# A change to a kernel

A Trainium2 kernel in raw Bass for eight cores. Each change is traced through the code before it is run; then its result is given, and at the end why.

## The inputs

From the reference program:

~~~python
D_MODEL = 1024
BATCH = 8
SEQ = 8192
DEPTH = 1
N_META = 16
BLOCK = 128
PAD = BLOCK - N_META
HG_HEADS = 4
HG_K = 128
HG_V = 128
HG_KW = HG_HEADS * HG_K
HG_VW = HG_HEADS * HG_V
SUB = 16
ATT_HEADS = 8
ATT_KV_HEADS = 2
HEAD_DIM = 64
ATT_QW = ATT_HEADS * HEAD_DIM
ATT_KVW = ATT_KV_HEADS * HEAD_DIM
WINDOW = 128
ROPE_THETA = 10000.0
N_BRANCH = 2
D_FF = ((-(-8 * D_MODEL // 3) + 255) // 256) * 256
EPS = 1e-5
ALPHA = (2.0 * DEPTH) ** 0.25
BETA = (8.0 * DEPTH) ** -0.25
SPLIT_SIZES = (HG_KW, HG_KW, HG_VW, HG_VW, ATT_QW, ATT_KVW, ATT_KVW, N_BRANCH * D_MODEL)
IN_W = sum(SPLIT_SIZES)
kernel_name = "hgrn2_swa_sink_hybrid_deepnorm"
def setup_inputs(seed: int = 0) -> dict:
    key = jax.random.key(seed)
    ks = jax.random.split(key, 18)
    f32 = jnp.float32
    nrm = lambda k, shape, s: jax.random.normal(k, shape, f32) * s
    return {
        "x": nrm(ks[0], (BATCH, SEQ, D_MODEL), 1.0),
        "meta_tokens": nrm(ks[1], (N_META, D_MODEL), 1.0),
        "ln_emb_g": 1.0 + nrm(ks[2], (D_MODEL,), 0.02),
        "ln_emb_b": nrm(ks[3], (D_MODEL,), 0.02),
        "w_in": nrm(ks[4], (DEPTH, D_MODEL, IN_W), D_MODEL ** -0.5),
        "hg_lower_bounds": nrm(ks[5], (DEPTH + 1, HG_KW), 0.1),
        "hg_norm_g": 1.0 + nrm(ks[6], (DEPTH, HG_V), 0.02),
        "attn_sinks": nrm(ks[7], (DEPTH, ATT_HEADS), 0.5),
        "w_branch_hg": nrm(ks[8], (DEPTH, HG_VW, D_MODEL), HG_VW ** -0.5),
        "w_branch_attn": nrm(ks[9], (DEPTH, ATT_QW, D_MODEL), ATT_QW ** -0.5),
        "w_out": nrm(ks[10], (DEPTH, D_MODEL, D_MODEL), BETA * D_MODEL ** -0.5),
        "ln1_g": 1.0 + nrm(ks[11], (DEPTH, D_MODEL), 0.02),
        "ln1_b": nrm(ks[12], (DEPTH, D_MODEL), 0.02),
        "w_ffn_in": nrm(ks[13], (DEPTH, D_MODEL, 2 * D_FF), D_MODEL ** -0.5),
        "w_ffn_out": nrm(ks[14], (DEPTH, D_FF, D_MODEL), BETA * D_FF ** -0.5),
        "ln2_g": 1.0 + nrm(ks[15], (DEPTH, D_MODEL), 0.02),
        "ln2_b": nrm(ks[16], (DEPTH, D_MODEL), 0.02),
    }
~~~

## The kernel

This version passes the check below. Parts that the changes do not touch are left out, as marked.

~~~python
import math
import numpy as np
import concourse.bass as bass
import concourse.mybir as mybir
from concourse.bass_utils import run_bass_kernel_spmd
F32 = mybir.dt.float32
BF16 = mybir.dt.bfloat16
U32 = mybir.dt.uint32
AF = mybir.ActivationFunctionType
ALU = mybir.AluOpType
D = 1024
SEQ = 8192
NTILES = SEQ // 128 + 1
# ... lines 14 to 17 left out
EPS = 1e-5
# ... lines 19 to 22 left out
NT = SEQ // 128
NG = NT // 4
# ... lines 25 to 31 left out
P_S5 = (0, 1, 1, 1)
# ... lines 33 to 44 left out
        self.htc, self.hbf, self.mA = s("act_hT"), s("act_hbf"), s("act_meta")
# ... lines 46 to 49 left out
        self.aset = s("act_setup")
# ... lines 51 to 53 left out
        self.dset, self.mD, self.dl = s("dve_setup"), s("dve_meta"), s("dve_ln_step")
# ... lines 55 to 68 left out
        self.hs = [s("d_hs%d" % i) for i in range(4)]
# ... lines 70 to 73 left out
        self.ogT, self.wq, self.rt = s("d_ogT"), s("d_wq"), s("d_rt")
# ... lines 75 to 79 left out
        self.qs, self.xbh, self.wbs = s("d_qs"), s("d_xbh"), s("d_wbs")
        self.gemb, self.meta, self.hgc = s("d_gemb"), s("d_meta"), s("d_hgc_am")
        self.snk, self.sl = s("d_snk"), s("d_sl")
        self.lg, self.lb = s("d_last_gate"), s("d_last_branch")
        self.tm0 = s("d_meta_transposes")
# ... lines 85 to 104 left out
def x_buf(t):
    g, s = (t - 1) // 4, (t - 1) % 4
    return (s, g + 1) if g < 2 else (s % 2, 2 * g - 1 + s // 2)
def build():
# ... lines 109 to 125 left out
    w_o = din("w_o", [128, 8 * 1024])
# ... lines 127 to 129 left out
    sinks = din("sinks", [1, 1024])
# ... lines 131 to 137 left out
    h_d = dint("h_scr", [NTILES * 128, D], F32)
    r_d = dint("r_scr", [NTILES * 128, D], F32)
    wqf_d = dint("wqf_bf", [4, 128, 2048], BF16)
# ... lines 141 to 143 left out
    rows = lambda d, t: d[t * 128:(t + 1) * 128, :]
# ... lines 145 to 151 left out
    Gemb, Bemb = sb("Gemb", [128, D], F32), sb("Bemb", [128, D], F32)
    xA = sb.many("xA", [128, D], F32, 2)
    hbf = sb.many("hbf", [128, D], BF16, 2)
# ... lines 155 to 176 left out
    ktok = sb.many("ktok", [128, 4, 128], BF16, 2)
# ... lines 178 to 190 left out
    EX = sb.many("EX", [128, 2, 512], BF16, 2)
    EY = sb.many("EY", [128, 2, 512], BF16, 2)
    rd = sb("rd", [128, 512], F32)
    wq = sb("wq", [128, 2048], BF16)
# ... lines 195 to 200 left out
    m12 = sb("m12", [128, 1024], F32)
    mT = sb("mT", [128, 8, 512], BF16)
    xB = sb("xB", [128, D], F32)
    wo = sb("wo", [128, 8, 1024], BF16)
# ... lines 205 to 210 stand in the diff
    wgl = [wg[0][:], wg[1][:], wq[:], kd[0][:].rearrange("p a b c -> p (a b c)"), wg[0][:], wg[1][:], wq[:], wg[0][:]]
    qd0 = qd[0][:].rearrange("p a b c -> p (a b c)")
    wbl = [wb[0][:], wb[1][:], qd0[:, 0:1024], qd0[:, 1024:2048], wb[0][:], wb[1][:], wb[0][:], wb[1][:]]
    sb = Place(nc, shared_end)
    G1, B1 = sb("G1", [128, D], F32), sb("B1", [128, D], F32)
    h1 = sb.many("h1", [128, D], F32, 3)
    h1b = sb.many("h1b", [128, D], BF16, 8)
# ... lines 218 to 225 left out
    zb = sb.many("zb", [128, D], F32, 2)
    G2, B2 = sb("G2", [128, D], F32), sb("B2", [128, D], F32)
    hr = sb.many("hr", [128, D], F32, 3)
# ... lines 229 to 232 left out
    S = Sems(nc)
    gs = lambda t: ((t - 1) // 4, (t - 1) % 4)
    p_s1 = lambda t: P_S1[min((t - 1) // 4, 2)][(t - 1) % 4]
    n_ln = lambda t: 1 if t == 1 else t + 1
    N_LN1 = NT + 1
    half = lambda t, i: t[:, i * 512:(i + 1) * 512]
    C_AKV, C_QF, C_AQ, C_V, C_HG = 0, (1, 2, 3, 4), 5, 6, 7
    C_G, C_O, C_FF = 8, 32, 40
# ... lines 241 to 243 left out
    n_ln1 = lambda p: N_LN1 + p + 1
    tile1 = lambda p: 8 * (p // 8) + 1 + turn[p % 8]
    NU = 4 * NJ
    meta_rows = slice(M0, M1)
    wide = [flat(hT[k]).bitcast(F32) for k in (1, 2)]
# ... lines 249 to 254 stand in the diff
        return E[:, g, h * 256:(h + 1) * 256]
    def tensor(e):
        def mm8(o, left, right):
# ... lines 258 to 260 left out
        def wait_cast(a, b):
            for i in range(max(a, b - 4), b):
                e.wait_ge(S.cv[i % 4], cast_n(i))
        def transposes(t):
            g, s = gs(t)
            e.wait_ge(S.hbf, t)
# ... lines 267 to 270 left out
            for c in range(8):
                i = e.matmul(pair(2)[:, c * 128:(c + 1) * 128], hbf[t % 2][:, c * 128:(c + 1) * 128], ident,
                             start=True, stop=True)
            i.then_inc(S.tr, 1)
        def meta_kv():
            wait_cast(C_AKV, C_AKV + 1)
            e.wait_ge(S.tm0, 16)
            mm8(ps[M0:M1, 7, 0:256], lambda c: hTm[:, c, :], lambda c: wakv[:, c, :]).then_inc(S.mp, 1)
        def meta_f(h):
            wait_cast(C_QF[h], C_QF[h] + 1)
            if h == 1:
                e.wait_ge(S.mD, 3)
            elif h > 1:
# ... lines 284 to 286 left out
        def meta_state():
# ... lines 288 to 290 left out
            e.wait_ge(S.tm0, 48)
            e.wait_ge(S.mA, 18)
            for h in range(4):
                i = e.matmul(ps[:, 6, h * 128:(h + 1) * 128], ktok[0][M0:M1, h, :],
                             vb[0][M0:M1, h * 128:(h + 1) * 128], start=True, stop=True)
            i.then_inc(S.mp, 1)
        def qf(g, h):
            w = wq0[h] if g == 0 else wq
            if g == 0:
                wait_cast(C_QF[h], C_QF[h] + 1)
            else:
                e.wait_ge(S.wq, 16 * (4 * (g - 1) + h + 1))
# ... lines 303 to 326 left out
        def fA(t):
            g, s = gs(t)
            e.wait_ge(S.dd, 4 * g + 4)
            e.wait_ge(S.mD if t == 1 else S.ta, 16 if t == 1 else t - 1)
# ... lines 331 to 418 left out
        def s5(t, p):
            g, s = gs(t)
            if t == 1:
                wait_cast(C_O, C_O + 8)
# ... lines 423 to 496 left out
        for G in range(1, NG):
# ... lines 498 to 610 left out
        def last_gate(c, p):
            sem, n = ((S.wg[0], 4 * g + 1), (S.wg[1], 4 * g + 1), (S.wq, 4 * g + 1), (S.lg, 1), (S.wg[0], 4 * g + 2),
# ... lines 613 to 679 left out
        for E in range(NE):
            for s in range(4):
                e.wait_ge(S.hA[s], 32 * (E + 1))
            for j in range(NJ):
# ... lines 684 to 691 left out
                elif E > 0:
# ... lines 693 to 707 left out
            for i8 in range(8):
# ... lines 709 to 714 left out
                elif i8 > 3:
# ... lines 716 to 725 left out
    def scalar(e):
        act = e.activation
        v3 = lambda a: a.rearrange("p (c t) -> p c t", c=8)
        def cast_h(t):
            e.wait_ge(S.hn, n_ln(t))
            if t in (9, 10):
                e.wait_ge(S.tr, t - 2)
            elif t > 10:
                g, s = gs(t - 2)
# ... lines 735 to 741 stand in the diff
            e.copy(out=hT[g][:, :, s * 128:(s + 1) * 128], in_=v3(pair(2))).then_inc(S.htc, 1)
        def ex(t):
            a = 256 if t == 1 else 0
# ... lines 745 to 749 left out
            act(out=EX[t % 2][:, :, a:512], in_=ps[:, 4:6, a:512], func=AF.Exp, scale=0.125).then_inc(S.ex, 1)
        def ey(t):
            e.wait_ge(S.fy, t)
            if t > 1:
                act(out=EY[t % 2][0:M1, :, :], in_=ps[0:M1, 4:6, :], func=AF.Exp, scale=0.125).then_inc(S.ey, 1)
            else:
                act(out=EY[1][0:M1, :, 0:256], in_=ps[0:M1, 4:6, 0:256], func=AF.Exp, scale=0.125)
                act(out=EY[1][M0:M1, :, 256:512], in_=ps[M0:M1, 4:6, 256:512], func=AF.Exp, scale=0.125).then_inc(S.ey, 1)
        def vb_thg(t):
# ... lines 759 to 762 left out
            elif t == 2:
                e.wait_ge(S.mp, 7)
            e.copy(out=vb[t % 2][:], in_=bank(P_VHG[s], 0)).then_inc(S.vb, 1)
# ... lines 766 to 777 left out
        def state(t):
            if t <= NT:
# ... lines 780 to 782 left out
                e.copy(out=Rbf[t % 2][:], in_=Tst[:]).then_inc(S.rbf, 1)
# ... lines 784 to 791 left out
        def mix(t, p):
            if t == 1:
                e.wait_ge(S.bsc, 8)
            elif 2 < t < NT - 6:
                e.wait_ge(S.rs[t % 2], 16 * ((t - 1) // 2))
            elif t == NT - 7:
                e.wait_ge(S.rs[1], 8 * (NT - 8))
            if t == NT - 6:
                e.wait_ge(S.br, 8 * (NG - 1))
                e.wait_ge(S.gk, 16 * (NG - 1))
            if t == NT:
                e.wait_ge(S.mt, 8 * NG)
            if t % 2 == 0 and t < NT - 6:
                e.wait_ge(S.mt, 8 * ((t - 1) // 4) + 8)
            o = mix_buf(t)
            e.wait_ge(S.s5, t)
            act(out=o, in_=pair(p), func=AF.Copy, scale=0.5 / ALPHA).then_inc(S.mx, 1)
# ... lines 809 to 818 left out
        def decays(g, h):
# ... lines 820 to 823 left out
            act(out=einv[:], in_=lnb[h % 2][:], func=AF.Exp, scale=-1.0, bias=cln[:, h:h + 1]).then_inc(S.ei, 1)
            act(out=lnb[h % 2][:], in_=lnb[h % 2][:], func=AF.Exp, bias=clp[:, h:h + 1]).then_inc(S.eb, 1)
        def denominators(t):
# ... lines 827 to 831 left out
            act(out=rd[:], in_=rd[:], func=AF.Exp, scale=-1.0).then_inc(S.rd, 1)
        def values(t):
            s = gs(t)[1]
            e.wait_ge(S.s1, t)
            v = bank(p_s1(t), 1)
            e.copy(out=va[t % NQT][:], in_=v[:, 128:256])
            e.copy(out=vy[0:64, t % NQT, :], in_=v[64:128, 128:256]).then_inc(S.va, 1)
        e.preload_act_table_set(SET_T)
        e.wait_ge(S.dset, 5)
        act(out=cC2[:], in_=cC2[:], func=AF.Tanh, scale=0.5).then_inc(S.aset, 1)
        e.preload_act_table_set(SET_L)
        e.wait_ge(S.dset, 6)
        act(out=c1m[:], in_=c1m[:], func=AF.Ln).then_inc(S.aset, 1)
# ... lines 845 to 866 stand in the diff
            e.preload_act_table_set(SET_T)
            if k == 0:
                cast_h(5)
# ... lines 870 to 883 left out
            if k:
                values(1)
                values(2)
# ... lines 887 to 889 left out
            for h in (k, k + 1):
                e.wait_ge(S.mD, 4 + h % 2 + 3 * k)
                act(out=mei[:, m(h)], in_=mlb[:, m(h)], func=AF.Exp, scale=-1.0, bias=cln[:, h:h + 1]).then_inc(S.mA, 1)
                act(out=mlb[:, m(h)], in_=mlb[:, m(h)], func=AF.Exp, bias=clp[:, h:h + 1]).then_inc(S.mA, 1)
# ... lines 894 to 896 left out
        values(3)
        copy_hT(8)
        values(4)
        e.wait_ge(S.mp, 6)
        e.copy(out=vb[0][M0:M1, :], in_=ps[M0:M1, 7, :]).then_inc(S.mA, 1)
        e.preload_act_table_set(SET_T)
        state(1)
        def first_h1(p):
            e.wait_ge(S.hn, n_ln1(p))
            if p == 0:
                e.wait_ge(S.dd, NT)
                e.wait_ge(S.s1, NT)
            e.copy(out=h1b[turn[p]][:], in_=h1[p % 3][:]).then_inc(S.h1b, 1)
        for G in range(NG):
            g = G - 1
            gates, nxt, norm = G > 0, G + 1 < NG, G + 2 < NG
            for s in range(4):
                t = 4 * G + s + 1
                ex(t)
                if s == 0 and G > 1:
                    mix(t - 5, P_S5[3])
                vb_thg(t)
                ey(t)
                if gates:
                    if s == 3:
                        mix(t - 7, P_S5[0])
# ... lines 923 to 927 left out
                if gates and s < 3:
                    c = (1, 4, 6)[s]
                    gate(g, c, P_G[c])
                if norm:
                    if s == 3:
# ... lines 933 to 964 stand in the diff
            gate(g, c, (0, 1, 0, 2, 3, 2, 3, 2)[c])
            if c == 0:
                first_h1(6)
            elif c == 3:
                first_h1(7)
        for k in range(4):
            mix(NT - 3 + k, k)
# ... lines 972 to 979 left out
        def cast_h1(E, p):
            k = turn[p % 8]
            e.wait_ge(S.hn, n_ln1(p))
            e.wait_ge(S.hA[k % 4], 32 * (E + 1))
            e.copy(out=h1b[k][:], in_=h1[p % 3][:]).then_inc(S.h1b, 1)
# ... lines 985 to 988 left out
        for E in range(NE):
            for j in range(NJ):
# ... lines 991 to 994 left out
                e.copy(out=tA[J % 2][:], in_=Q(J, 1)).then_inc(S.cpa, 1)
# ... lines 996 to 998 left out
                e.copy(out=tC[J % 2][:], in_=Q(J, 2)).then_inc(S.cpc, 1)
                e.wait_ge(S.pr, 7 * J + 3)
                e.copy(out=tB[J % 2][:], in_=Q(J, 0)).then_inc(S.cpb, 1)
# ... lines 1002 to 1012 left out
    def vector(e):
        tt, stt, ts = e.tensor_tensor, e.scalar_tensor_tensor, e.tensor_scalar
        v4 = lambda a: a.rearrange("p (j t) -> p j t", t=128)
        def ln_stats(n, b, G, r=slice(0, 128), eps=EPS):
            k = n % 2
            if n > 2:
                e.wait_ge(S.pw, n - 2)
            e.bn_stats(out=st6[k][r, 0, :], in_=b[r, 0:512])
            e.bn_stats(out=st6[k][r, 1, :], in_=b[r, 512:1024]).then_inc(S.dl, 1)
            e.wait_ge(S.dl, 3 * n - 2)
            e.bn_aggr(out=mv[k][r, :], in_=st6[k][r].rearrange("p a b -> p (a b)")).then_inc(S.dl, 1)
            e.wait_ge(S.dl, 3 * n - 1)
            ts(out=rs[k][r, :], in0=mv[k][r, 1:2], scalar1=eps, scalar2=None, op0=ALU.add).then_inc(S.ve, 1)
        def ln_centre(n, b, G, r=slice(0, 128)):
            k = n % 2
            stt(out=b[r, :], in0=b[r, :], scalar=mv[k][r, 0:1], in1=G[r, :], op0=ALU.subtract, op1=ALU.mult).then_inc(S.dl, 1)
        def ln_scale(n, b, B, r=slice(0, 128)):
            k = n % 2
            e.wait_ge(S.pw, n)
            e.wait_ge(S.dl, 3 * n)
            stt(out=b[r, :], in0=b[r, :], scalar=rs[k][r, 0:1], in1=B[r, :], op0=ALU.mult, op1=ALU.add).then_inc(S.hn, 1)
        def ln0_stats(t):
            k, n = x_buf(t)
# ... lines 1036 to 1047 stand in the diff
            e.wait_ge(S.ha[p % 3], 16 * (p // 3 + 1))
            ln_stats(n_ln1(p), h1[p % 3], G1, eps=EPS / (ALPHA * ALPHA))
        def ln1_c(p):
            ln_centre(n_ln1(p), h1[p % 3], G1)
        def ln1_s(p):
            ln_scale(n_ln1(p), h1[p % 3], B1)
# ... lines 1054 to 1062 left out
        def mask_A(t):
# ... lines 1064 to 1066 left out
            elif t == 2:
                e.wait_ge(S.mD, 17)
# ... lines 1069 to 1078 left out
        def decay_state(t):
            if t > NT:
                return
            if t == 1:
                e.wait_ge(S.mD, 16)
# ... lines 1084 to 1132 left out
        def attend(t):
            g, s = gs(t)
            e.wait_ge(S.rd, t)
            if t == 5:
                e.wait_ge(S.hs[3], 32)
                e.wait_ge(S.hbf, 8)
# ... lines 1139 to 1152 left out
        def rope(t):
            e.wait_ge(S.va, t)
            e.wait_ge(S.rt, 16 * t)
            if t > 1:
                e.wait_ge(S.qk, t - 1)
            else:
                e.wait_ge(S.mD, 2)
            rope_mults(pair(p_s1(t))[:, 0:640], 10, slice(0, 128)).then_inc(S.rp, 1)
        def merge(g, c, p):
# ... lines 1162 to 1164 left out
            if n > 0:
                e.wait_ge(S.mt, n)
                if c == 0 and 0 < g < NG - 1:
                    e.wait_ge(S.rs[0], 32 * g)
            else:
                e.wait_ge(S.aset, 8)
                e.wait_ge(S.dset, 12)
# ... lines 1172 to 1176 left out
        fill(ident, 1.0).then_inc(S.dset, 1)
        fill(rm[:], 1.0)
        fill(onesm[:], 0.0).then_inc(S.dset, 1)
        e.wait_ge(S.dset, 2)
# ... lines 1181 to 1184 left out
        for b in [vy, vz] + A_sb + [EX[1]] + EY[0:1]:
            fill(flat2(b), 0.0)
        fill(flat2(EY[1]), 0.0).then_inc(S.dset, 1)
        e.wait_ge(S.hgc, 32)
        ts(out=lbw[:, 8:9], in0=lbw[:, 8:9], scalar1=0.5, scalar2=None, op0=ALU.mult).then_inc(S.dset, 1)
        tt(out=cC2[:], in0=lbw[:, 0:4], in1=lbw[:, 4:8], op=ALU.subtract).then_inc(S.dset, 1)
        e.wait_ge(S.aset, 1)
        ts(out=c1m[:], in0=cC2[:], scalar1=0.5, scalar2=0.5, op0=ALU.mult, op1=ALU.add).then_inc(S.dset, 1)
        e.wait_ge(S.aset, 2)
        ts(out=cln[:], in0=c1m[:], scalar1=64.0, scalar2=None, op0=ALU.mult).then_inc(S.dset, 1)
        ts(out=clp[:], in0=c1m[:], scalar1=-64.0, scalar2=None, op0=ALU.mult).then_inc(S.dset, 1)
        ts(out=cC2[:], in0=cC2[:], scalar1=-0.25, scalar2=0.25, op0=ALU.mult, op1=ALU.add).then_inc(S.dset, 1)
# ... lines 1197 to 1210 stand in the diff
        e.wait_ge(S.mD, 1)
        tt(out=qkr[0][meta_rows, 0:128], in0=t1[meta_rows, 0:128], in1=t2[meta_rows, 0:128], op=ALU.add).then_inc(S.mD, 1)
        e.wait_ge(S.dset, 3)
        vm = ps[meta_rows, 7, 128:256].unsqueeze(1)
        e.tensor_copy(out=vz[0:N_META, :, :], in_=vm.to_broadcast([N_META, 2, 128]))
        e.tensor_copy(out=vy[meta_rows, :, :], in_=vm.to_broadcast([N_META, NQT, 128])).then_inc(S.mD, 1)
        ln0_a(6)
        ln0_b(6)
        m = lambda h: slice(16 * h, 16 * h + 16)
        def meta_scan(h):
            e.wait_ge(S.mA, 4 + h % 2 + 8 * (h // 2))
            e.tensor_tensor_scan(out=mlb[:, m(h)], data0=rm[:, 0:16], data1=mlb[:, m(h)], initial=0.0, op0=ALU.mult,
                                 op1=ALU.add).then_inc(S.mD, 1)
        def meta_k(h):
            e.wait_ge(S.mA, 7 + 2 * (h % 2) + 8 * (h // 2))
            stt(out=kdm[:, h, M0:M1], in0=mth[:, m(h)], scalar=-1.0, in1=mei[:, m(h)], op0=ALU.add,
                op1=ALU.mult).then_inc(S.mD, 1)
            ts(out=Dm[:, h:h + 1], in0=mlb[:, 16 * h + 15:16 * h + 16], scalar1=cie[:, h:h + 1], scalar2=None,
               op0=ALU.mult).then_inc(S.mD, 1)
        q_swish(0, 0)
        q_swish(0, 1)
# ... lines 1232 to 1242 stand in the diff
        for h in range(2, 4):
            meta_scan(h)
            scan(0, h)
        e.wait_ge(S.aset, 8)
        slo = EX[0][64:65, :, :].rearrange("p g q -> p (g q)")
        tt(out=slo, in0=snk[64:65, :], in1=slo, op=ALU.subtract).then_inc(S.dset, 1)
        rope(1)
# ... lines 1250 to 1259 stand in the diff
        rope(4)
        e.wait_ge(S.tm0, 32)
        e.tensor_copy(out=qkT[:, :, 3:5, 128:144],
                      in_=kTm[:].unsqueeze(1).to_broadcast([128, NQT, 2, 16])).then_inc(S.mk, 1)
        e.wait_ge(S.mp, 7)
        e.tensor_copy(out=Tst[:].rearrange("p h v -> p (h v)"), in_=ps[:, 6, :]).then_inc(S.mD, 1)
        decay_state(1)
        e.wait_ge(S.tm0, 48)
        fill(flat2(A_sb[0]), 0.0).then_inc(S.mD, 1)
        for G in range(NG):
            g = G - 1
            gates, nxt, norm = G > 0, G + 1 < NG, G + 2 < NG
            for s in range(4):
                t = 4 * G + s + 1
                if gates and s == 3:
                    merge(g, 7, P_B[7])
                mask_A(t)
# ... lines 1277 to 1298 stand in the diff
                    merge(g, (0, 3, 5)[s], P_B[(0, 3, 5)[s]])
                if nxt:
                    scan(G + 1, s)
# ... lines 1302 to 1311 stand in the diff
                        q_decay(G + 1, s)
                        rope(t + 4)
                    else:
                        rope(t + 4)
                        q_decay(G + 1, s)
        g = NG - 1
        for c in range(8):
            merge(g, c, (2, 3, 1, 0, 1, 0, 1, 3)[c])
            if c == 1:
                ln1_a(7)
                ln1_c(7)
            elif c == 2:
                ln1_s(7)
# ... lines 1325 to 1343 left out
        for E in range(NE):
            for j in range(NJ):
# ... lines 1346 to 1350 left out
                if E == 0 and j == 11:
                    e.wait_ge(S.gk, 16 * NG)
# ... lines 1353 to 1377 left out
                elif part == 2:
                    ln1_s(p)
            if E + 1 < NE:
                p = 8 * E + 14
                ln1_a(p)
                ln1_c(p)
                ln1_s(p)
            for i8 in range(8):
# ... lines 1386 to 1403 left out
                if E + 1 < NE:
                    p = 8 * E + 15
                    if i8 == 0:
                        ln1_a(p)
                        ln1_c(p)
                    if i8 in (1, 3, 5, 6):
                        half_sums(E + 1, (1, 3, 5, 6).index(i8))
                    if i8 == 2:
                        ln1_s(p)
                if i8 < 7 or E + 1 == NE:
                    ln2_s(i)
    def gpsimd(e):
        tt = e.tensor_tensor
        def power(n):
            e.wait_ge(S.ve, n)
            if n == 1:
                e.wait_ge(S.dset, 1)
            tt(out=rs[n % 2][:], in0=rs[n % 2][:], in1=cneg[:, 0:1], op=ALU.pow).then_inc(S.pw, 1)
        def cast(i, dst, src):
            if i > 3:
                e.wait_ge(S.cv[i % 4], 16 * (i // 4))
            e.dma_start(out=dst, in_=src).then_inc(S.cv[i % 4], 16)
        def cast_qf(h):
            cast(C_QF[h], wq0[h][:], w_qf[h])
        def cast_gate(c):
# ... lines 1429 to 1434 stand in the diff
                e.wait_ge(S.dset, 4)
                e.wait_ge(S.qf, 4)
                e.wait_ge(S.qs, 64)
            for k in range(2):
                e.tensor_scalar(out=mT[:, 4 * k + h, :], in0=xB[:, 512 * k:512 * k + 512], scalar1=lbw[:, 8:9],
                                scalar2=None, op0=ALU.mult).then_inc(S.bsc, 1)
        def select(E, h, p1, older, sem):
# ... lines 1442 to 1445 left out
            if sem is not None:
                i.then_inc(sem, 1)
        def mask_x(t):
            e.wait_ge(S.ex, t)
            if t > 1:
                select(EX[t % 2], 0, 128, True, None)
            select(EX[t % 2], 1, 128, False, S.sx)
        def mask_y(t):
            e.wait_ge(S.ey, t)
            if t > 1:
                select(EY[t % 2], 1, 64, True, None)
            select(EY[t % 2], 0, M1, False, S.sy)
# ... lines 1458 to 1468 left out
        def rotate(t):
# ... lines 1470 to 1472 left out
            elif t == 2:
                e.wait_ge(S.tm0, 32)
# ... lines 1475 to 1483 left out
        def cast_ffn(j, k):
            if k == 0:
                cast(C_FF + 3 * j, wfi_d[j, :, :, 640:896], w_fi[j, :, :, 256:512])
            else:
                cast(C_FF + 3 * j + k, wfo_d[j, k * 64 - 64:k * 64, :], w_fo[j, k * 64 - 64:k * 64, :])
        def add_mix(p):
            t = tile1(p)
            e.wait_ge(S.hl[p % 3], 16 * (p // 3 + 1))
            if p % 8 == 0:
                for k in range(2):
                    e.wait_ge(S.rs[k], 8 * (p + 8))
            e.dma_start(out=h1[p % 3][:], in_=rows(r_d, t), accum_op=ALU.add).then_inc(S.ha[p % 3], 16)
        e.wait_ge(S.dset, 1)
# ... lines 1497 to 1503 left out
        cast(C_AKV, flat(wakv), w_akv)
        power(1)
        cast_qf(0)
        power(2)
        cast_qf(1)
        power(3)
        cast_qf(2)
        power(4)
        power(5)
        cast_qf(3)
        power(6)
        cast(C_AQ, flat(waq), w_aq)
        power(7)
# ... lines 1517 to 1525 stand in the diff
            g = G - 1
            gates, nxt, norm = G > 0, G + 1 < NG, G + 2 < NG
            for s in range(4):
# ... lines 1529 to 1548 stand in the diff
                    for k in ((0,), (1, 2))[s % 2]:
                        cast_ffn(u // 4, k)
# ... lines 1551 to 1578 stand in the diff
                power(n_ln1(7))
            elif c in (3, 5):
                add_mix(8 + c // 4)
        add_mix(10)
        def gated(J):
# ... lines 1584 to 1587 left out
            if J == 11:
                e.wait_ge(S.gk, 16 * NG)
# ... lines 1590 to 1598 left out
        for E in range(NE):
            for j in range(NJ):
# ... lines 1601 to 1609 left out
                elif E > 0:
                    power2(8 * E - 1)
                p, part = step(E, j - 1)
                if part == 0:
                    power(n_ln1(p))
                if E + 1 < NE and j in (9, 12, 15, 18, 21):
                    add_mix(8 * E + 11 + (j - 9) // 3)
            gated(J)
            if E + 1 < NE:
                power(n_ln1(8 * E + 14))
            for i8 in range(8):
# ... lines 1621 to 1623 left out
                if E + 1 < NE and i8 == 0:
                    power(n_ln1(8 * E + 15))
                if E + 2 < NE and 3 < i8 < 7:
                    add_mix(8 * (E + 2) + i8 - 4)
    def sync(e):
        load = lambda o, i, sem: e.dma_start(out=o, in_=i).then_inc(sem, 16)
        turned = lambda o, i, sem: e.dma_start_transpose(out=o, in_=i).then_inc(sem, 16)
        bc = lambda row: row.partition_broadcast(128)
        def wait_cast(a, b):
            for i in range(max(a, b - 4), b):
                e.wait_ge(S.cv[i % 4], cast_n(i))
        def load_x(t):
# ... lines 1636 to 1649 stand in the diff
                    e.wait_ge(S.rp, t - 1)
                else:
                    e.wait_ge(S.mD, 1)
                load(rt[:], rows(rope_t, t), S.rt)
        def turn_qk(t):
# ... lines 1655 to 1657 left out
            turned(qkT[:, t % NQT, :, 0:128], qkr[t % 2][:], S.qkT[t % 2])
        def copy_v(t):
            if t <= NT:
# ... lines 1661 to 1663 left out
                else:
                    e.wait_ge(S.mD, 3)
                load(vz[16:80, t % 2, :], va[t % NQT][0:64, :], S.vz[t % 2])
        def turn_k(t):
            g, s = gs(t)
            e.wait_ge(S.dd, 4 * g + 4)
            if t > 2:
                e.wait_ge(S.fst, t - 2)
            elif t == 2:
                e.wait_ge(S.mp, 7)
            turned(ktok[t % 2][:], kd[g % 2][:, s, :, :].rearrange("p h t -> p (h t)"), S.kt[t % 2])
        def turn_og(t):
            g, s = gs(t)
            e.wait_ge(S.og, t)
            if t == 5:
                e.wait_ge(S.hs[2], 32)
                e.wait_ge(S.hbf, 8)
            if g > 1 and s == 0:
                e.wait_ge(S.br, 8 * (g - 1))
            turned(ogT[g % 2][:, :, s * 128:(s + 1) * 128], og[:], S.ogT)
        def turn_h(t):
            g, s = gs(t)
            e.wait_ge(S.hbf, t)
            if g > 2:
                e.wait_ge(S.gk, 16 * (g - 2))
            turned(hT[g % 3][:, :, s * 128:(s + 1) * 128], hbf[t % 2][:], S.hT[s])
        def load_wq(n):
            g, h = n // 4 + 1, n % 4
            if g < NG:
                e.wait_ge(S.qf, 4 * g + h)
                if n == 0:
                    e.wait_ge(S.qs, 64)
                load(wq[:], wqf_d[h], S.wq)
        def load_wg(n):
            if n < 8 * NG:
# ... lines 1699 to 1702 left out
                else:
                    e.wait_ge(S.qf, 4)
                    e.wait_ge(S.qs, 64)
                load(wg[n % 2][:], wgb_d[n % 8, :, 0:2048], S.wg[n % 2])
        def load_wb(n):
            if n < 8 * NG:
                if n < 8:
                    wait_cast(C_G + 3 * (n % 8), C_G + 3 * (n % 8) + 3)
                if n > 1:
                    e.wait_ge(S.br, n - 1)
                else:
                    e.wait_ge(S.wbs, 128)
                load(wb[n % 2][:], wgb_d[n % 8, :, 2048:3072], S.wb[n % 2])
        def load_gate(c):
            g = NG - 1
            if c == 2:
                e.wait_ge(S.qf, 4 * NG)
# ... lines 1720 to 1749 left out
        def load_branch(h):
            e.wait_ge(S.bsc, 2 * h) if h else e.wait_ge(S.mA, 1)
            load(xB[:], w_bh[h], S.xbh)
        def load_h(p):
            if p < 8 * NE:
                if p > 2:
                    e.wait_ge(S.h1s[p % 3], 16 * (p // 3))
                    e.wait_ge(S.h1b, p - 2)
                else:
                    if p == 0:
                        e.wait_ge(S.hbf, NT)
                        for k in range(4):
                            e.wait_ge(S.hs[k], 16 * max(x_buf(t)[1] for t in range(1, NT + 1) if x_buf(t)[0] == k))
                            e.wait_ge(S.hT[k], 16 * (NG - 2))
                load(h1[p % 3][:], rows(h_d, tile1(p)), S.hl[p % 3])
        def store_h1(p):
            e.wait_ge(S.hn, n_ln1(p))
            load(rows(h_d, tile1(p)), h1[p % 3][:], S.h1s[p % 3])
        def turn_h1(p):
            E, k = p // 8, turn[p % 8]
            e.wait_ge(S.h1b, p + 1)
            if p == 0:
                e.wait_ge(S.s1, NT)
                e.wait_ge(S.dd, NT)
                e.wait_ge(S.qk, NT)
                for i in range(2):
                    e.wait_ge(S.qkT[i], 16 * (NT // 2))
            elif p % 8 == 0:
                e.wait_ge(S.pr, 7 * NJ * E)
                e.wait_ge(S.su, 4 * E)
            turned(hA[k // 4][:, :, (k % 4) * 128:(k % 4 + 1) * 128], h1b[k][:], S.hA[k % 4])
        def load_wr(J):
            if J < NJ * NE:
                if J > 2:
                    e.wait_ge(S.pr, 7 * (J - 2))
                for a in range(2):
                    q = (2 * J + a) % 6
                    load(wr[q][:].rearrange("p c m n -> p (c m n)"),
                         wfi_d[J % NJ, :, 2 * a:2 * a + 2, :].rearrange("p c n -> p (c n)"), S.wr[q])
        def load_hr(i):
# ... lines 1790 to 1793 left out
            load(hr[i % 3][:], rows(h_d, i + 1), S.hr[i % 3])
        def store_out(i):
            e.wait_ge(S.hn2, i + 1)
            load(rows(out, i), zb[i % 2][:], S.o[i % 2])
        load(lbw[:], hg_c, S.hgc)
        load(am[:], amask, S.hgc)
# ... lines 1800 to 1851 stand in the diff
            n = 8 * g
            for s in range(4):
                t = 4 * G + s + 1
                u = 8 * (G - 2) + 2 * s
                if t > 1 and s == 0:
                    turn_k(t)
                if G == 1 and s == 0:
                    load_wb(0)
                if gates and s == 0 and G > 1:
                    store_mix(t - 5)
                if gates and s == 1:
                    load_wg(n + 4)
                if gates and s == 3:
# ... lines 1865 to 1872 stand in the diff
                if gates and s == 3:
                    load_wb(n + 9)
                if gates and s == 1:
                    load_wb(n + 4)
# ... lines 1877 to 1879 left out
                if gates:
# ... lines 1881 to 1884 left out
                if s < 3:
                    load_x(t + 9)
                if gates and s < 3:
                    load_wg(n + (3, 6, 8)[s])
                if G == 1 and s == 0:
                    load_wb(1)
                if t + 3 <= NT and t > 1:
                    turn_qk(t + 3)
                if t > 1:
                    load_rope(t + 4)
# ... lines 1895 to 1905 stand in the diff
                    load_wq(4 * G + 1)
                    load_wb(2)
                    load_wb(3)
                if G == 0 and s == 0:
                    load_branch(2)
                elif G == 0 and s == 1:
                    load_wg(0)
                elif G == 0 and s == 2:
                    load_wg(1)
                if norm and s == 3:
                    turn_h(t + 7)
                    load_x(t + 9)
                if gates and s == 3:
                    store_mix(t - 6)
                if nxt and not (G == 1 and s == 0):
                    load_wq(4 * G + s + 1)
                if G > 1:
# ... lines 1923 to 1929 stand in the diff
                if G == 0 and s > 1:
                    e.wait_ge(S.bsc, 8)
                    store_branch(s - 2)
                if norm and s == 3:
                    turn_h(t + 8)
                if not nxt and s == 1:
                    load_gate(2)
                    load_gate(3)
# ... lines 1938 to 1952 stand in the diff
        store_h1(6)
        load_gate(4)
        turn_h1(6)
        load_gate(5)
        load_branch_last(4)
        load_h(9)
        load_branch_last(5)
        load_gate(6)
        store_h1(7)
        turn_h1(7)
        load_gate(7)
        load_branch_last(6)
        load_h(10)
# ... lines 1966 to 1978 left out
        for E in range(NE):
            done = []
            for j in range(NJ + 2):
# ... lines 1982 to 1986 left out
                if E == 0:
                    if j == 0:
# ... lines 1989 to 1991 left out
                        e.wait_ge(S.mt, 8 * NG)
                    if 0 < j <= NJ // 2:
                        for k in range(2 * j - 2, 2 * j):
                            load(wfo[:, k, :], wfo_d[k], S.wfo)
                    if j == 13:
                        load(G2[:], bc(ln2_g), S.gb)
                        load(B2[:], bc(ln2_b), S.gb)
# ... lines 1999 to 2041 left out
def _in_maps(inputs, cores):
    rope_t, amask = _const_tables()
    f = lambda a: np.ascontiguousarray(np.asarray(a, dtype=np.float32))
    def rows(w):
        k, n = w.shape[0] // 128, w.shape[1]
        return f(w.reshape(k, 128, n).transpose(1, 0, 2).reshape(128, k * n))
# ... lines 2048 to 2092 left out
~~~

## The check

Each version is built for the chip and then run in the instruction-level simulator with its race detector on. The run must end, and the outputs must be finite and agree with the reference within bounds. A version can fail by a data race, a semaphore race, a deadlock, NaN or inf, wrong values, a read of memory that it has not written, or a refusal by the build. The simulator fills memory that was never written with NaN and refuses most reads of bytes that still belong to an earlier tile.

## Change 1, to the kernel above

~~~diff
--- before.py
+++ after.py
@@ -205,6 +205,8 @@
     p1_end = sb.at
     flat = lambda t: t[:].rearrange("p a b -> p (a b)")
     x0 = [xA[0][:], xA[1][:], flat(ogT[1]).bitcast(F32), flat(aoT[1]).bitcast(F32)]
+    wo4 = flat(wo).bitcast(F32)
+    x_of = lambda t: wo4[:, (t - 5) * D:(t - 4) * D] if 4 < t < 9 else x0[x_buf(t)[0]]
     ident, hm = thG[0][:, 0:128], thG[1]
     snk, kdm = m12, A_sb[0]
     wq0 = [wq, wg[0], wg[1], flat(mT)[:, 0:2048]]
@@ -249,6 +251,10 @@
     mixb = [xB[:], flat(ogT[0]).bitcast(F32), flat(aoT[0]).bitcast(F32), wide[0][:, 0:D], wide[0][:, D:2 * D],
             wide[1][:, 0:D], wide[1][:, D:2 * D], m12[:]]
     mix_buf = lambda t: mixb[t - (NT - 7)] if t > NT - 8 else xB[:] if t % 2 else m12[:]
+    def mid(G, s):
+        return {(NG - 2, 2): 0, (NG - 2, 3): 1, (NG - 1, 0): 2, (NG - 1, 2): 4}.get((G, s))
+    def end(G, s):
+        return {(NG - 1, 1): 3, (NG - 1, 2): 5, (NG - 1, 3): 6}.get((G, s))
     def step(E, j):
         return (8 * (E + 1) + (j - 2) // 3, (j - 2) % 3) if E + 1 < NE and 1 < j < 20 else (0, -1)
     def Eh(E, g, h):
@@ -735,7 +741,7 @@
                 e.wait_ge(S.hT[s], 16 * (g - 1))
             elif t > 2:
                 e.wait_ge(S.tr, t - 2)
-            e.copy(out=hbf[t % 2][:], in_=x0[x_buf(t)[0]]).then_inc(S.hbf, 1)
+            e.copy(out=hbf[t % 2][:], in_=x_of(t)).then_inc(S.hbf, 1)
         def copy_hT(t):
             g, s = gs(t)
             e.wait_ge(S.tr, t)
@@ -845,22 +851,20 @@
         e.wait_ge(S.dset, 7)
         act(out=cie[:], in_=cln[:], func=AF.Exp).then_inc(S.aset, 1)
         erow = lambda b, p: b[p:p + 1, :, :].rearrange("p g q -> p (g q)")
+        e.wait_ge(S.snk, 32)
+        for p in (64, 96):
+            act(out=snk[p:p + 1, :], in_=snk[p:p + 1, :], func=AF.Exp).then_inc(S.aset, 1)
+        e.wait_ge(S.aset, 5)
+        e.wait_ge(S.dset, 3)
+        for i in range(2):
+            e.copy(out=erow(EY[i], 96), in_=snk[96:97, :]).then_inc(S.aset, 1)
+        e.copy(out=erow(EX[0], 64), in_=snk[64:65, :]).then_inc(S.aset, 1)
         for t in range(1, 5):
             cast_h(t)
             copy_hT(t)
             if t == 1:
                 e.wait_ge(S.hn, 2)
                 e.copy(out=hm[M0:M1, :], in_=xB[M0:M1, :]).then_inc(S.mA, 1)
-            elif t == 2:
-                e.wait_ge(S.snk, 32)
-                for p in (64, 96):
-                    act(out=snk[p:p + 1, :], in_=snk[p:p + 1, :], func=AF.Exp).then_inc(S.aset, 1)
-            elif t == 3:
-                e.wait_ge(S.aset, 5)
-                e.wait_ge(S.dset, 3)
-                for i in range(2):
-                    e.copy(out=erow(EY[i], 96), in_=snk[96:97, :]).then_inc(S.aset, 1)
-                e.copy(out=erow(EX[0], 64), in_=snk[64:65, :]).then_inc(S.aset, 1)
         e.wait_ge(S.dset, 10)
         for k in (0, 2):
             m = lambda h: slice(16 * h, 16 * h + 16)
@@ -933,32 +937,32 @@
                         cast_h(t + 7)
                 if gates and s == 3:
                     mix(t - 6, P_S5[1])
-                if not nxt and s > 0:
-                    first_h1(2 * s - 2)
+                for p in ((0, 1), (), (3,), (5,))[s] if not nxt else ():
+                    first_h1(p)
                 if nxt:
                     tanh_qf(G + 1, s)
                 e.preload_act_table_set(SET_L)
                 if nxt:
                     log_f(G + 1, s)
                 denominators(t)
+                if gates and s == 3:
+                    mix(t - 5, P_S5[2])
                 if norm and s != 2:
                     cast_h(t + 8)
                 if nxt:
                     decays(G + 1, s)
                     if s == 1 or not gates:
                         values(t + 4)
-                if gates and s == 3:
-                    mix(t - 5, P_S5[2])
-                    if nxt:
-                        values(t + 4)
+                if gates and s == 3 and nxt:
+                    values(t + 4)
                 e.preload_act_table_set(SET_T)
                 if gates and s in (0, 2):
                     c = 2 if s == 0 else 7
                     gate(g, c, P_G[c])
                     if nxt:
                         values(t + 4)
-                if not nxt and s > 0:
-                    first_h1(2 * s - 1)
+                for p in ((2,), (), (4,), ())[s] if not nxt else ():
+                    first_h1(p)
         g = NG - 1
         mix(NT - 4, P_S5[3])
         for c in range(8):
@@ -1036,12 +1040,10 @@
             e.wait_ge(S.x[k], 16 * n)
             ln_stats(n_ln(t), x0[k], Gemb)
         def ln0_a(t):
-            if t == 1:
-                e.wait_ge(S.gemb, 32)
             ln0_stats(t)
-            ln_centre(n_ln(t), x0[x_buf(t)[0]], Gemb)
+            ln_centre(n_ln(t), x_of(t), Gemb)
         def ln0_b(t):
-            ln_scale(n_ln(t), x0[x_buf(t)[0]], Bemb)
+            ln_scale(n_ln(t), x_of(t), Bemb)
         def ln1_a(p):
             if p == 0:
                 e.wait_ge(S.gb, 32)
@@ -1197,14 +1199,19 @@
         e.wait_ge(S.dset, 9)
         ts(out=c1m[:], in0=cC2[:], scalar1=-1.0, scalar2=1.0, op0=ALU.mult, op1=ALU.add).then_inc(S.dset, 1)
         ts(out=cqs[:], in0=cC2[:], scalar1=-0.5, scalar2=None, op0=ALU.mult).then_inc(S.dset, 1)
-        ln0_a(1)
-        ln0_b(1)
+        ln0_stats(1)
+        e.wait_ge(S.gemb, 32)
+        ln_centre(1, x_of(1), Gemb)
         e.wait_ge(S.meta, 32)
         ln_stats(2, xB, Gemb, meta_rows)
+        ln0_b(1)
         ln_centre(2, xB, Gemb, meta_rows)
+        ln0_stats(2)
         ln_scale(2, xB, Bemb, meta_rows)
         for t in range(2, 6):
-            ln0_a(t)
+            ln_centre(n_ln(t), x_of(t), Gemb)
+            if t < 5:
+                ln0_stats(t + 1)
             ln0_b(t)
         e.wait_ge(S.mp, 1)
         rope_mults(ps[meta_rows, 7, 0:128], 2, meta_rows).then_inc(S.mD, 1)
@@ -1232,11 +1239,11 @@
         for h in range(2):
             meta_scan(h)
             scan(0, h)
-        ln0_a(7)
         for h in range(2):
             meta_k(h)
             k_decay(0, h)
             q_decay(0, h)
+        ln0_a(7)
         ln0_b(7)
         q_swish(0, 2)
         q_swish(0, 3)
@@ -1250,10 +1257,10 @@
         meta_k(2)
         k_decay(0, 2)
         q_decay(0, 2)
-        rope(2)
         meta_k(3)
         k_decay(0, 3)
         q_decay(0, 3)
+        rope(2)
         ln0_a(8)
         ln0_b(8)
         rope(3)
@@ -1277,22 +1284,22 @@
                 swish(t)
                 if norm:
                     ln0_stats(t + 8)
-                elif not nxt and s > 0:
-                    ln1_a(2 * s - 1)
+                elif mid(G, s) is not None:
+                    ln1_a(mid(G, s))
                 if gates and s == 1:
                     merge(g, 2, P_B[2])
                 add_state(t)
                 decay_state(t + 1)
                 mean_o(t)
                 if norm:
-                    ln_centre(n_ln(t + 8), x0[x_buf(t + 8)[0]], Gemb)
-                elif not nxt and s > 0:
-                    ln1_c(2 * s - 1)
+                    ln_centre(n_ln(t + 8), x_of(t + 8), Gemb)
+                elif mid(G, s) is not None:
+                    ln1_c(mid(G, s))
                 norm_o(t)
                 if norm:
                     ln0_b(t + 8)
-                elif not nxt and s > 0:
-                    ln1_s(2 * s - 1)
+                elif mid(G, s) is not None:
+                    ln1_s(mid(G, s))
                 if nxt:
                     q_swish(G + 1, s)
                 if gates and s < 3:
@@ -1302,10 +1309,10 @@
                 attend(t)
                 if gates and s < 3:
                     merge(g, (1, 4, 6)[s], P_B[(1, 4, 6)[s]])
-                if not nxt:
-                    ln1_a(2 * s)
-                    ln1_c(2 * s)
-                    ln1_s(2 * s)
+                if end(G, s) is not None:
+                    ln1_a(end(G, s))
+                    ln1_c(end(G, s))
+                    ln1_s(end(G, s))
                 if nxt:
                     k_decay(G + 1, s)
                     if gates and s in (0, 2):
@@ -1429,6 +1436,12 @@
             for k in range(2):
                 cast(C_G + 3 * c + k, wgb_d[c, 64 * k:64 * k + 64, 0:2048], w_g[c, 64 * k:64 * k + 64, :])
             cast(C_G + 3 * c + 2, wgb_d[c, :, 2560:3072], w_ba[c])
+        def cast_wo(a):
+            for k in range(4):
+                e.wait_ge(S.hs[k], 32)
+            e.wait_ge(S.hbf, 8)
+            for k in range(a, a + 4):
+                cast(C_O + k, wo[:, k, :], w_o[:, k * 1024:(k + 1) * 1024])
         def scale_branch(h):
             e.wait_ge(S.xbh, 16 * (h + 1))
             if h == 0:
@@ -1517,9 +1530,11 @@
         cast(C_V, flat(wv), w_v)
         cast(C_HG, flat(whg), w_hg)
         power(8)
+        cast_gate(0)
         rotate(1)
         rotate(2)
         power(9)
+        cast_gate(1)
         rotate(3)
         rotate(4)
         for G in range(NG):
@@ -1529,20 +1544,22 @@
                 t = 4 * G + s + 1
                 if gates and s == 3:
                     merge(g, 7)
-                if nxt and not norm and s == 3:
-                    for p in range(3):
-                        add_mix(p)
                 mask_x(t)
                 mask_y(t)
                 if gates and s == 1:
                     merge(g, 2)
                 if norm:
                     power(n_ln(t + 8))
-                elif not nxt and s > 0:
-                    power(n_ln1(2 * s - 1))
+                elif mid(G, s) is not None:
+                    power(n_ln1(mid(G, s)))
                 norm_o(t)
-                if not nxt and s > 1:
-                    add_mix(2 * s)
+                if G == NG - 2 and s == 1:
+                    for p in range(3):
+                        add_mix(p)
+                if not nxt and s == 1:
+                    add_mix(4)
+                elif not nxt and s == 3:
+                    add_mix(6)
                 u = 8 * (G - 2) + 2 * s
                 if 1 < G and u < NU:
                     weight_sums(u)
@@ -1551,28 +1568,30 @@
                 if G == 0:
                     if s < 2:
                         scale_branch(2 * s)
-                    cast_gate((0, 1, 2, 4)[s])
-                    if s > 1:
-                        cast_gate(2 * s - 1)
+                        scale_branch(2 * s + 1)
+                    if s < 3:
+                        cast_gate(2 * s + 2)
+                        cast_gate(2 * s + 3)
                     else:
-                        scale_branch(2 * s + 1)
+                        cast_wo(0)
                 if gates and s < 3:
                     merge(g, (0, 3, 5)[s])
                     merge(g, (1, 4, 6)[s])
                 if 1 < G and u < NU:
                     weight_sums(u + 1)
                 if G == 1 and s == 0:
-                    cast_gate(6)
-                    cast_gate(7)
-                elif G == 1 and s < 3:
-                    for k in range(4 * s - 4, 4 * s):
-                        cast(C_O + k, wo[:, k, :], w_o[:, k * 1024:(k + 1) * 1024])
+                    cast_wo(4)
                 if nxt:
                     rotate(t + 4)
                 else:
-                    power(n_ln1(2 * s))
-                    if s > 0:
-                        add_mix(2 * s + 1)
+                    if end(G, s) is not None:
+                        power(n_ln1(end(G, s)))
+                    if s == 0:
+                        add_mix(3)
+                    elif s == 1:
+                        add_mix(5)
+                    elif s == 3:
+                        add_mix(7)
         for c in range(8):
             merge(NG - 1, c)
             if c == 1:
@@ -1636,14 +1655,18 @@
             if t > NT:
                 return
             k, n = x_buf(t)
-            if t > 4:
+            if 4 < t < 9:
+                e.wait_ge(S.x[k], 16)
+            elif t > 8:
                 e.wait_ge(S.hs[k], 16 * (n - 1))
-                e.wait_ge(S.hbf, t - 4 if t < 11 else t - 2)
-            load(x0[k], rows(x, t - 1), S.x[k])
+                e.wait_ge(S.hbf, t - 8 if t < 11 else t - 2)
+            load(x_of(t), rows(x, t - 1), S.x[k])
         def store_h(t):
             k, n = x_buf(t)
             e.wait_ge(S.hn, n_ln(t))
-            load(rows(h_d, t), x0[k], S.hs[k])
+            if 4 < t < 9:
+                e.wait_ge(S.hs[k], 16)
+            load(rows(h_d, t), x_of(t), S.hs[k])
         def load_rope(t):
             if t <= NT:
                 if t > 1:
@@ -1800,52 +1823,53 @@
         load_x(1)
         load(Gemb[:], bc(ln_emb_g), S.gemb)
         load(Bemb[:], bc(ln_emb_b), S.gemb)
+        for p in (64, 96):
+            load(snk[p:p + 1, :], sinks, S.snk)
         load(xB[M0:M1, :], meta, S.meta)
         load(rt[M0:M1, :], rope_t[PAD:128, :], S.meta)
         load_x(2)
         load_x(3)
         load_x(4)
-        for p in (64, 96):
-            load(snk[p:p + 1, :], sinks, S.snk)
+        load_x(5)
         store_h(1)
-        load_x(5)
+        load_x(6)
         e.wait_ge(S.mA, 1)
         turned(hTm[:], hm[M0:M1, :], S.tm0)
+        load_x(7)
         store_h(2)
-        load_x(6)
+        load_x(8)
         store_h(3)
-        load_x(7)
+        wait_cast(C_QF[0], C_QF[0] + 1)
+        load(wqf_d[0], wq[:], S.qs)
         store_h(4)
-        load_x(8)
         e.wait_ge(S.mD, 2)
         e.wait_ge(S.tm0, 16)
         turned(kTm[:], qkr[0][M0:M1, 0:128], S.tm0)
         load_rope(1)
-        wait_cast(C_QF[0], C_QF[0] + 1)
-        load(wqf_d[0], wq[:], S.qs)
-        store_h(5)
         for h in range(1, 4):
             wait_cast(C_QF[h], C_QF[h] + 1)
             load(wqf_d[h], wq0[h] if h == 3 else wq0[h][:], S.qs)
+        store_h(5)
         store_h(6)
         load_x(9)
+        load_branch(0)
         store_h(7)
-        load_branch(0)
         for t in range(1, 5):
             load_rope(t + 1)
             turn_qk(t)
             if t < 3:
                 copy_v(t)
+            if t == 2:
+                e.wait_ge(S.mD, 15)
+                e.wait_ge(S.tm0, 32)
+                turned(ktok[0][:], kdm[:].rearrange("p h t -> p (h t)"), S.tm0)
+                load_wq(0)
             if t == 3:
+                turn_k(1)
                 store_h(8)
-                turn_k(1)
-        e.wait_ge(S.mD, 15)
-        e.wait_ge(S.tm0, 32)
-        turned(ktok[0][:], kdm[:].rearrange("p h t -> p (h t)"), S.tm0)
         e.wait_ge(S.dset, 12)
         for i in range(2):
             load(EY[i][97:98, :, :], EX[0][64:65, :, :], S.sl)
-        load_wq(0)
         for G in range(NG):
             g = G - 1
             gates, nxt, norm = G > 0, G + 1 < NG, G + 2 < NG
@@ -1865,8 +1889,8 @@
                     load_wg(n + 9)
                 if t > 1:
                     copy_v(t + 1)
-                if not nxt and s > 0:
-                    store_h1(2 * s - 2)
+                for p in ((1,), (2,), (3,), (5,))[s] if not nxt else ():
+                    store_h1(p)
                 if norm and s == 3:
                     turn_h(t + 5)
                     turn_h(t + 6)
@@ -1895,11 +1919,17 @@
                 if s < 3:
                     turn_k(t + 1)
                 turn_og(t)
+                if gates and s < 3 and not (G == 1 and s == 0):
+                    load_wb(n + (2, 5, 7)[s])
                 if norm:
                     store_h(t + 8)
-                elif not nxt and s > 0:
-                    store_h1(2 * s - 1)
-                    load_h(2 * s + 1)
+                if G == NG - 2 and s == 3:
+                    store_h1(0)
+                elif not nxt and s == 0:
+                    load_h(3)
+                    load_h(4)
+                elif not nxt and s == 2:
+                    store_h1(4)
                 if G == 0 and s < 2:
                     load_branch(2 * s + 1)
                 if G == 1 and s == 0:
@@ -1923,7 +1953,6 @@
                     store_wso(u)
                     load_wst(u + 1)
                 if gates and s < 3 and not (G == 1 and s == 0):
-                    load_wb(n + (2, 5, 7)[s])
                     load_wb(n + (3, 6, 8)[s])
                 if gates and s == 3:
                     store_mix(t - 5)
@@ -1938,15 +1967,18 @@
                 elif not nxt and s == 2:
                     load_branch_last(2)
                     load_branch_last(3)
-                if not nxt and s > 0:
-                    turn_h1(2 * s - 2)
-                    load_h(2 * s + 2)
-                    turn_h1(2 * s - 1)
+                for p in ((), (0, 1, 2), (), (4, 5))[s] if not nxt else ():
+                    turn_h1(p)
+                if not nxt and s == 1:
+                    load_h(5)
+                elif not nxt and s == 2:
+                    load_h(6)
+                    turn_h1(3)
+                    load_h(7)
                 if G == NG - 2 and s == 0:
                     e.wait_ge(S.hn, N_LN1)
                     load(G1[:], bc(ln1_g), S.gb)
                     load(B1[:], bc(ln1_b), S.gb)
-                if G == NG - 2 and s == 1:
                     for p in range(3):
                         load_h(p)
         store_mix(NT - 4)
~~~

### Trace

1. The hunks in order.
 - Names: `wo4`, `x_of` (tiles 5 to 8 in `wo`), `mid`, `end`.
 - Scalar: `cast_h` reads `x_of`; the sink block moves ahead of the tile loop; `first_h1` is re-dealt; `mix(t - 5)` moves up.
 - Vector: `ln0_a` and `ln0_b` centre and scale `x_of(t)`, and the `gemb` wait moves; setup LayerNorms interleave; `ln0_a(7)` and `rope(2)` move; LN1 follows `mid`/`end`.
 - GpSimd: `cast_wo`; gate casts and `add_mix` are re-dealt.
 - Sync: `load_x` and `store_h` use `x_of`; setup loads, `load_wb`, `load_h`, `store_h1` and `turn_h1` are re-dealt.

2. Space and index of `x_of`. `wo` is [128, 8, 1024] bf16, 16384 bytes per partition, which is 4096 fp32 words. Tile 5 takes words 0:1024 and tile 8 takes 3072:4096. This fits, with no new allocation.

3. Does `wo` get its weights while tiles 5 to 8 are alive? `cast_wo` waits `S.hs[k] >= 32` for all four k and `S.hbf >= 8`. `x_buf(5..8)` is (0..3, 2), so 32 means that the second store on each semaphore has landed. Each store waited on `hn`, so the vector writes are over, and hbf 8 covers the last cast. No wait cycle forms: store 8 needs `power(9)`, issued before the G loop, and `copy_hT(8)` in setup shows that tile 8 is cast early. Closed.

4. DMA semaphores. `load_x(5)` shares `S.x[0]` with tile 1 and now waits `S.x[k] >= 16`; `store_h(5)` waits `S.hs[0] >= 16`. So two DMAs on one semaphore are not in flight together, which is the hazard the Trainium skill's DMA page names. `load_x(9)` writes `x0[0]` after hs[0] 32 and hbf 1; `load_x(10)` after hs[1] 32 and hbf 2; `load_x(11)` after hs[0] 48 and hbf 9. Closed.

5. Does every consumer of tiles 5 to 8 use the new address? `load_x`, `store_h`, `cast_h`, `ln_centre` and `ln_scale` use `x_of(t)`. The statistics do not; the hunk's context keeps
 `e.wait_ge(S.x[k], 16 * n)`
 `ln_stats(n_ln(t), x0[k], Gemb)`.
 For t = 5, k = 0 and n = 2: the wait proves that raw tile 5 is in `wo4[:, 0:1024]`, but `bn_stats` reads `x0[0]`, `xA[0]`. Its last writer is `ln0_b(1)`, so it holds normalised tile 1. Tile 6 reads tile 2, tile 7 reads tile 3 in `ogT[1]`, and tile 8 reads tile 4 in `aoT[1]`. For t = 9 on, `x_of(t)` is `x0[k]` again.

6. Is that read a race or stale memory instead? `x0[0]` is next written by `load_x(9)`, which needs store 5, hence `hn` of tile 5, hence its statistics. `turn_og(5)` overwrites `ogT[1]` only after `hs[2] >= 32`, and `attend(5)` waits `hs[3] >= 32`. `store_h(1)` only reads. The bytes are written and finite, so the finding is one of values alone.

7. How large is the error? Tile 5 is centred and scaled with a mean near 0 and a variance near 1, those of an already normalised row. A raw row of 1024 normals has a mean of about ±0.03 and a deviation of about 1 ± 0.022, with the worst of 512 rows several times that. `h` of tiles 5 to 8 is therefore off by a few percent, and keys, values and the HGRN state inherit it. LN1 removes much of the shift and scale on the residual path, so the output error is smaller. The bound itself is not printed; this remains a doubt.

8. LayerNorm counters. stats(1) gives dl 1 and 2, centre(1) 3, stats(2) 4 and 5, centre(2) 6, stats of n = 3 gives 7 and 8. At t = 2: centre(3) is 9, stats(4) 10 and 11. At t = 5: centre(6) is 18. Centre n always precedes stats n+1, so `3 * n - 2` and its fellows hold. `rs[k]` is rewritten at n only after scale n-2. Gemb is awaited before its first read. Closed.

9. Sink block. Aset becomes 4 and 5 at the exps and 6, 7, 8 at the copies, as before, after `snk` 32 and dset 3. SET_L is already loaded for Ln and Exp. Closed.

10. Cast numbering. Gates 0, 1, then 2 to 7, give 8 to 31; `cast_wo(0)` gives 32 to 35, `cast_wo(4)` 36 to 39, then FFN from 40. It is monotone, so the four-way `cv` wait holds. Scale 1 needs `load_branch(1)`, which sync reaches after `turn_og(1)` and `store_h(9)`; their GpSimd parts precede it.

11. Setup transposes. The `ktok[0]` transpose waits mD 15, set by `meta_k(3)`, now ahead of `rope(2)`. `load_rope(3)` before it waits rp 2, met by `rope(2)`, whose row was loaded at t = 1. The vector queue depends on nothing behind that transpose until `rope(4)`. `load_wq(0)` waits qf 4 and qs 64; the tensor order there is left out, but no cycle shows.

12. LN1 schedule with NG = 16. Vector order is p = 0 and 1 in G 14, then 2, 3, 4, 5, 6 in G 15, then 7; GpSimd powers match. `load_h(0..2)` at (14,0) precedes `add_mix(0..2)` at (14,1). `load_h(4)` needs h1s[1] 16 from `store_h1(1)` and h1b 2 from `first_h1(1)`, both in s = 0. `load_h(5)` needs h1b 3, `load_h(6)` h1s[0] 32, `load_h(7)` h1b 5; each is issued earlier. `turn_h1` runs 0 to 5 in order. The overlay under `h1b` is left out.

13. `load_wb` and `mix(t - 5)` move a few lines; the order of their own counts is kept. The tensor lines between are left out, and nothing printed closes a cycle.

14. Weighing. The only definite fault is step 5: four tiles normalised with other tiles' statistics, on every schedule. It leaves synchronisation sound and values finite, so the run should end and fail the comparison. The alternative is that the bounds absorb the damped few-percent error, since LN1 and LN2 renormalise. Wrong values is the forecast.

Verdict before the run: it gives wrong values (chance of passing: 25 in 100).

### Result

The version deadlocked.

~~~text
DeadlockException: Deadlock detected!
simulate(): machine quiescent with 5 timeline(s) still parked — deadlock:
  Core 0: ACT waits for DVE, DVE waits for PL, PL waits for SP, SP waits for ACT.
  Core 0: ACT is stuck at I-24119 (EventSemaphore, just before kernel.py:797): dve_m12 (Sem159) is 125 and must be >= 126. DVE I-30607 (TensorScalarPtr, kernel.py:1174) would add 1, but comes 1 instruction after I-30606, where DVE is stuck; 2 more instructions would add to it.
  Core 0: DVE is stuck at I-30606 (EventSemaphore, just before kernel.py:1174): pool_mt (Sem176) is 124 and must be >= 125. PL I-36530 (TensorTensor, kernel.py:1481) would add 1, but comes 6 instructions after I-36524, where PL is stuck; 3 more instructions would add to it.
  Core 0: PL is stuck at I-36524 (EventSemaphore, just before kernel.py:1508): d_hl2 (Sem230) is 32 and must be >= 48. SP I-41155 (DMACopy, kernel.py:1648) would add 16, but comes 46 instructions after I-41109, where SP is stuck; 17 more instructions would add to it.
  Core 0: SP is stuck at I-41109 (EventSemaphore, just before kernel.py:1648): act_mix (Sem134) is 60 and must be >= 61. ACT I-24125 (Activation, kernel.py:814) would add 1, but comes 6 instructions after I-24119, where ACT is stuck; 3 more instructions would add to it.
  Core 0: PE is stuck at I-11535 (EventSemaphore, just before kernel.py:265): dve_m12 (Sem159) is 125 and must be >= 126. DVE I-30607 (TensorScalarPtr, kernel.py:1174) would add 1, but comes 1 instruction after I-30606, where DVE is stuck; 2 more instructions would add to it.
~~~

## Trying a fix

PL waits for `d_hl2` >= 48 at `add_mix(8)`, after last-loop merge 3 (`pool_mt` 124 = 8*15+4): 16*(8//3+1) = 48. The old sync code issued `load_h(8)` through `load_h(2 * s + 2)` at s = 3. The re-deal issues 3 to 7, then 9 and 10, and loses 8. The 48 would come only from a later load, likely `load_h(11)`, behind SP's wait for `act_mix` 61. ACT reaches `mix(61)` after gates needing `dve_m12` 126; DVE needs `pool_mt` 125, merge 4 behind `add_mix(8)`. The repair must restore load 8 after store 5 and cast 5; s = 3 after `turn_h1(5)` provides both. Step 5's separate fault is also mended: statistics of tiles 5 to 8 must read `x_of(t)`.

~~~diff
--- before.py
+++ after.py
@@ -1039,5 +1039,5 @@
             k, n = x_buf(t)
             e.wait_ge(S.x[k], 16 * n)
-            ln_stats(n_ln(t), x0[k], Gemb)
+            ln_stats(n_ln(t), x_of(t), Gemb)
         def ln0_a(t):
             ln0_stats(t)
@@ -1976,4 +1976,6 @@
                     turn_h1(3)
                     load_h(7)
+                elif not nxt and s == 3:
+                    load_h(8)
                 if G == NG - 2 and s == 0:
                     e.wait_ge(S.hn, N_LN1)
~~~

`load_h(8)` needs `h1s[2]` 32, from stores 2 and 5, and `h1b` 6, which `turn_h1(5)` has already awaited; all are issued earlier. `hl[2]` then reaches 48 without the `act_mix` wait, so the cycle opens. The statistics now read the awaited bytes in `wo`. No space is added. The remaining risk is a race or wait in left-out lines of the last phase, which the deadlocked run never reached. Chance of passing: 85 in 100.

The patched version passed the check.

The pass confirms that the restored load opens the cycle and that the last phase, which the first run never reached, ends with accepted values; the version was not run on a chip. The load cures the deadlock and gives up no part of the change. No run separated the hunks, so neither the need for the statistics hunk nor the size of its error is proven. The naming of `load_h(11)` was a guess at left-out lines.

## Why change 1 failed

The deciding rule comes from the code: a wait for a count needs its increment, and each queue issues in order, so an increment behind a wait that depends on it never comes. Before the change, the loop supplied p = 8 through `load_h(2 * s + 2)` at s = 3, ahead of the tail's `load_h(9)`. The count would be missing on a chip too, so it would hang there (not run).

The second fault, which step 5 read from the code, has its own rule: a wait on a DMA's count shows that its data is in the buffer that this DMA wrote, not in another, so the statistics must read the buffer that `load_x` filled. Before the change both were `x0[k]`.

The trace in hindsight. Step 12 went wrong. Its "each is issued earlier" is true of loads 4 to 7, but it checked only the preconditions of loads that the new code lists and assumed that the list was complete. The unchanged `elif c in (3, 5):` branch still consumes p = 8. Counting producers against `add_mix` for p = 0 to 10 shows the gap.

Step 14 is false for the same reason: "It leaves synchronisation sound and values finite, so the run should end". Its "The only definite fault is step 5" is false too, since the missing load is another.

The fault that step 5 found is real in the code, and the patched version does not have it. Whether it alone exceeds the bounds was not run.

To carry over. When a change re-deals a loop's loads into hand-written lists, list the indices issued before and after, and match each one against the waits of its consumer, including those in an unchanged tail.
